# A change to a kernel

A Trainium2 kernel in Tile. Each change is traced through the code before it is run; then its result is given, and at the end why.

## The inputs

From the reference program:

~~~python
D_MODEL = 1024
BATCH = 1
SEQ = 512
DEPTH = 2
DEC_BATCH = 1
DEC_SEQ = 512
PAST_LEN = 128
RET_WIDTH = D_MODEL // 2
RET_HEADS = 4
RET_HEAD_DIM = RET_WIDTH // RET_HEADS
HY_WIDTH = D_MODEL // 4
POOL_WIDTH = D_MODEL // 4
POOL_GROUPS = 4
POOL_GROUP_DIM = POOL_WIDTH // POOL_GROUPS
POOL_WINDOWS = (2, 4, 8, 16)
IN_WIDTH = 4 * RET_WIDTH + 3 * HY_WIDTH + POOL_WIDTH
CHUNK = 128
ROPE_THETA = 10000.0
HY_ORDER = 2
HY_EMB_BANDS = 16
HY_EMB_DIM = 1 + 2 * HY_EMB_BANDS
HY_FILTER_HIDDEN = 64
HY_MIN_DECAY = math.log(1e-2) / 1.5
HY_MAX_DECAY = math.log(1e-2) / 0.3
D_FF = 2816
PLE_DIM = 256
EPS = 1e-6
kernel_name = "hybrid_retention_hyena_pool_encoder"
~~~

The reference program's inputs, by name, type and shape:

~~~text
x_prompt: float32 [1, 512, 1024]
x_sample: float32 [1, 512, 1024]
p_prompt: float32 [2, 1, 512, 256]
p_sample: float32 [2, 1, 512, 256]
norm_mix: float32 [2, 1024]
w_in: float32 [2, 1024, 3072]
ret_decay_fwd: float32 [2, 4]
ret_decay_bwd: float32 [2, 4]
ret_gn: float32 [2, 512]
hy_short_conv: float32 [2, 3, 768]
hy_w1: float32 [2, 33, 64]
hy_b1: float32 [2, 64]
hy_freq: float32 [2, 64]
hy_w2: float32 [2, 64, 64]
hy_b2: float32 [2, 64]
hy_w3: float32 [2, 64, 1024]
hy_bias: float32 [2, 2, 256]
pool_w: float32 [2, 4, 64, 64]
pool_scale: float32 [2, 256]
w_out: float32 [2, 1024, 1024]
norm_ffn: float32 [2, 1024]
ffn_w_up: float32 [2, 1024, 5632]
ffn_conv: float32 [2, 3, 2816]
ffn_w_down: float32 [2, 2816, 1024]
ple_w: float32 [2, 256, 1024]
ple_gate_w: float32 [2, 1024, 1024]
ple_norm: float32 [2, 1024]
norm_final: float32 [1024]
~~~

## The kernel

This version passes the check below. Parts that the changes do not touch are left out, as marked.

~~~python
from contextlib import ExitStack
import numpy as np
import concourse.bass as bass
import concourse.tile as tile
from concourse import mybir
from concourse._compat import with_exitstack
F32 = mybir.dt.float32
F16 = mybir.dt.float16
I32 = mybir.dt.int32
ACTF = mybir.ActivationFunctionType
ALU = mybir.AluOpType
PSUM = bass.MemoryType.PSUM
DRAM = bass.MemoryType.DRAM
T = 512
DM = 1024
NB = DM // 128
DEPTH = 2
HEADS = 4
DFF = 2816
NPAIR = DFF // 128
THIRDS = [(0, 8), (8, 15), (15, 22)]
HYW = 256
EPS = 1e-6
WS = 64.0
QS = 8.0
PS = 8.0
VS = 4.0
MIXS = 16.0
FFS = 8.0
RS = 64.0
LAG = 5
LAT = {
    "cs": (0.9, 8.0),
    "h": (0.0, 8.0),
    "pool": (0.0, 11.0),
    "fold": (0.0, 6.0),
    "tok": (0.9, 4.0),
# ... lines 38 to 43 left out
    "x": (0, 3.0),
    "act": (0, 2.5),
    "xs": (0.0, 1.0),
    "e": (0.0, 3.0),
    "xf": (0.0, 4.0),
}
AHEAD = 2
V_NMIX, V_NFFN, V_PLE, V_GN, V_HYC, V_FC, V_PSC, V_LGF, V_LGB, V_END = 0, 8, 16, 24, 28, 46, 112, 114, 118, 122
def tile_order():
    names = ["v00", "v01", "v10", "v11"]
    for h, more in enumerate((["hy0", "hy1", "hy2", "hy3"], ["hy4", "hy5", "pl0"], ["pl1"], [])):
        names += [f"q{h}", f"k{h}", f"g{h}"] + more
    names += [f"o{m}" for m in range(NB)]
    for t, (a, b) in enumerate(THIRDS):
        for j in range(a, b):
            names += [f"fg{j}", f"fu{j}"]
        names += [f"d{t}_{m}" for m in range(NB)]
    names += ["p0", "p1"]
    names += [f"s{m}" for m in range(NB)]
    return names
TILES = tile_order()
TILE_AT = {n: i for i, n in enumerate(TILES)}
NT = len(TILES)
class Trunk:
    def __init__(self, ctx, tc, io, dbg=None, depth=DEPTH):
        self.tc, self.nc, self.io, self.dbg, self.depth = tc, tc.nc, io, dbg or {}, depth
        pool = lambda name, bufs, **k: ctx.enter_context(tc.tile_pool(name=name, bufs=bufs, **k))
        self.cp = pool("const", 1)
        self.wr = pool("wraw", 3)
        self.wp = pool("wsplit", LAG + AHEAD + 2)
        self.gp = pool("gen", 62)
        self.pp = pool("pad", 4)
        self.dp = pool("decay", 2)
        self.sp = pool("stat", 12)
        self.ps = pool("psum", 8, space=PSUM)
        self.dr = pool("dram", 1, space=DRAM)
        self.wt = {}
        self.wnext = 0
    def g(self, shape=(128, T), dt=F32, name="g"):
        return self.gp.tile(list(shape), dt, tag="g", name=name)
    def bank(self, shape=(128, T), dt=F32, name="ps"):
        return self.ps.tile(list(shape), dt, tag="ps", name=name)
    def act(self, out, in_, func=ACTF.Copy, **k):
        return self.nc.scalar.activation(out=out, in_=in_, func=func, **k)
    def stt(self, out, in0, scalar, in1, op0=ALU.mult, op1=ALU.add):
        return self.nc.vector.scalar_tensor_tensor(out=out, in0=in0, scalar=scalar, in1=in1, op0=op0, op1=op1)
    def tt(self, out, in0, in1, op, eng=None):
        return (eng or self.nc.vector).tensor_tensor(out=out, in0=in0, in1=in1, op=op)
    def ts(self, out, in0, s1, s2=None, op0=ALU.mult, op1=None, eng=None):
        k = {} if op1 is None else {"op1": op1}
        return (eng or self.nc.vector).tensor_scalar(out=out, in0=in0, scalar1=s1, scalar2=s2, op0=op0, **k)
    def load(self, out, in_):
        self.nc.sync.dma_start(out=out, in_=in_)
    def store(self, out, in_):
        self.nc.scalar.dma_start(out=out, in_=in_)
    def split(self, hi, lo, src, scale=1.0):
        self.act(hi, src, scale=scale)
        if isinstance(scale, float) and scale == 1.0:
            self.tt(lo, src, hi, ALU.subtract)
        else:
            self.stt(lo, src, scale, hi, ALU.mult, ALU.subtract)
    def dump(self, name, ap):
        if name in self.dbg:
            self.nc.sync.dma_start(out=self.dbg[name], in_=ap)
    def prep(self, upto):
        total = self.depth * NT
        while self.wnext < min(upto + 1, total):
            i = self.wnext
            name = TILES[i % NT]
            n = 1024
            if name[0] == "d":
                a, b = THIRDS[int(name[1])]
                n = (b - a) * 128
            raw = self.wr.tile([128, 1024], F32, tag="wraw", name="wraw")
            spl = self.wp.tile([128, 2, 1024], F16, tag="wspl", name="wspl")
            self.nc.sync.dma_start(out=raw[:, :n], in_=self.io["w"][i][:, :n])
            self.split(spl[:, 0, :n], spl[:, 1, :n], raw[:, :n], WS)
            self.wt[i] = spl
            self.wnext += 1
    def weight(self, layer, name, s):
        i = layer * NT + TILE_AT[name]
        self.pos[s] = i
        self.prep(i + AHEAD)
        return self.wt[i]
    def mm3(self, out, w, xs, n=8, order=None):
        order = list(order or range(n))
        wv = w[:, :, 0:n * 128].rearrange("p l (k f) -> p l k f", k=n)
        for i, kb in enumerate(order):
            first, last = i == 0, i == len(order) - 1
            x = xs[kb]
            self.nc.tensor.matmul(out, wv[:, 0, kb, :], x[:, 0], start=first, stop=False)
            self.nc.tensor.matmul(out, wv[:, 0, kb, :], x[:, 1], start=False, stop=False)
            self.nc.tensor.matmul(out, wv[:, 1, kb, :], x[:, 0], start=False, stop=last)
    def pass3(self, out, lh, ll, rh, rl, first, last):
        self.nc.tensor.matmul(out, lh, rh, start=first, stop=False)
        self.nc.tensor.matmul(out, lh, rl, start=False, stop=False)
        self.nc.tensor.matmul(out, ll, rh, start=False, stop=last)
    def rsqrt(self, src, n, scale):
        st = lambda dt, nm: self.sp.tile([128, 16], dt, tag="st", name=nm)[:, :n]
# ... lines 143 to 148 left out
        for _ in range(3):
# ... lines 150 to 152 left out
        return yf
    def sumsq(self, acc, x, scale=1.0, eng=None):
        sq = self.g(name="sq")
        self.act(sq, x, ACTF.Square, scale=scale)
        if acc is None:
            return sq
        new = self.g(name="acc")
        self.tt(new, acc, sq, ALU.add, eng)
        return new
    def load_first(self):
        nc, cp, io = self.nc, self.cp, self.io
        self.ident = cp.tile([128, 128], F32, name="ident")
        self.ident16 = cp.tile([128, 128], F16, name="ident16")
        self.ones = cp.tile([128, 128], F32, name="ones")
        nc.vector.memset(self.ones, 1.0)
        self.ones16 = cp.tile([128, 128], F16, name="ones16")
        nc.vector.memset(self.ones16, 1.0 / RS)
        self.load(self.ident, io["ident"])
        nc.vector.tensor_copy(self.ident16, self.ident)
        self.rope = cp.tile([128, 2, T], F32, name="rope")
    def consts(self):
        nc, cp, io = self.nc, self.cp, self.io
        self.vec, self.fcw, self.hcw, self.pscale, self.gns = [], [], [], [], []
        for l in range(self.depth):
            v = cp.tile([128, V_END], F32, name=f"vec{l}")
            self.load(v, io["vec"][l])
            f = cp.tile([128, 108], F32, name=f"scaled{l}")
            self.ts(f[:, 0:18], v[:, V_HYC:V_HYC + 18], 1.0 / WS)
            self.ts(f[:, 18:84], v[:, V_FC:V_FC + 66], 1.0 / WS)
            self.ts(f[:, 84:86], v[:, V_PSC:V_PSC + 2], MIXS)
            self.ts(f[:, 86:90], v[:, V_GN:V_GN + 4], MIXS / (PS * VS))
            self.vec.append(v)
            self.hcw.append(f[:, 0:18])
            self.fcw.append(f[:, 18:84])
            self.pscale.append(f[:, 84:86])
            self.gns.append(f[:, 86:90])
        self.nfin = cp.tile([128, NB], F32, name="nfin")
        self.load(self.nfin, io["nfin"])
        self.ddec = self.dr.tile([self.depth, HEADS, 128, 896], F32, name="ddec")
        self.xsp = self.dr.tile([2, NB, 128, T], F32, name="xsp")
    def log_sigmoid(self, out, x, n):
        st = lambda nm: self.sp.tile([128, 16], F32, tag="st", name=nm)[:, :n]
        ax, y, s, z, p = st("ax"), st("yy"), st("ss"), st("zz"), st("pp")
        self.ts(ax, x, -1.0)
        self.tt(ax, ax, x, ALU.min)
        self.act(y, ax, ACTF.Exp)
        self.ts(z, y, 2.0, None, ALU.add)
        self.nc.vector.reciprocal(out=z, in_=z)
        self.tt(s, y, z, ALU.mult)
        self.tt(z, s, s, ALU.mult)
        nc_ = [2.0 / (2 * k + 1) for k in range(9)]
        self.ts(p, z, nc_[8], nc_[7], ALU.mult, ALU.add)
        for k in range(6, -1, -1):
            self.tt(p, p, z, ALU.mult)
            self.ts(p, p, nc_[k], None, ALU.add)
        self.tt(p, p, s, ALU.mult)
        self.ts(ax, x, 0.0, None, ALU.min)
        self.tt(out, ax, p, ALU.subtract)
    def decay_thread(self, l, ev):
        nc, io = self.nc, self.io
        dpm = [[self.g(name="dpm")[:, 0:448] for _ in range(2)] for _ in range(2)]
        for c in range(2):
            for k in range(2):
                self.load(dpm[c][k], io["dpm"][:, k, c * 448:(c + 1) * 448])
        lg = self.cp.tile([128, 8], F32, name=f"lg{l}")
        self.log_sigmoid(lg, self.vec[l][:, V_LGF:V_LGF + 8], 8)
        yield 0.0, 4.0
        for h in range(HEADS):
            for c in range(2):
                d = self.g(name="dect")[:, 0:448]
                self.ts(d, dpm[c][1], lg[:, 4 + h:5 + h])
                self.stt(d, dpm[c][0], lg[:, h:h + 1], d)
                self.act(d, d, ACTF.Exp)
                self.store(out=self.ddec[l, h][:, c * 448:(c + 1) * 448], in_=d)
            yield 0.0, 8.0
# ... lines 228 to 230 left out
        c1 = 6.28125
# ... lines 232 to 241 left out
    def filter_thread(self, l, ev):
        nc, io = self.nc, self.io
# ... lines 244 to 268 left out
        S = [self.g([128, 2, HYW], name=f"fs{j}") for j in range(4)]
        D = [self.g([128, 2, HYW], name=f"fd{j}") for j in range(4)]
# ... lines 271 to 302 left out
        for k in range(2):
            for dst, X, op in ((sa, S, ALU.add), (sb, S, ALU.subtract), (da, D, ALU.add), (db, D, ALU.subtract)):
                t = self.g(name="fold")
                self.tt(t, fl(X[k]), fl(X[k + 2]), op, nc.gpsimd if k else None)
                dst.append(t)
        sa1 = self.g(name="fold1")
# ... lines 309 to 311 left out
        nc.vector.tensor_copy(da[0][0:1, :], fl(D[2])[0:1, :])
        use = [("r", 0, sa), ("r", 1, [sa1, sa[1]]), ("n", 0, sa), ("r", 2, sb), ("r", 3, sb),
               ("i", 0, db), ("i", 1, db), ("i", 2, da), ("i", 3, da)]
        self.kr, self.kd, self.kn = [None] * 4, [None] * 4, None
        mats = []
        for i, (kind, pr, src) in enumerate(use):
            while len(mats) < min(i + 3, len(use)):
                m = self.g([128, 2, 128], name="fmat")
                self.load(m, io["fdft"][len(mats)])
                mats.append(m)
            m = mats[i]
            p = self.bank(name="fp")
            for k in range(2):
                nc.tensor.matmul(p, m[:, k, :], src[k], start=k == 0, stop=k == 1)
            kt = self.g(name="khat")
            self.tt(kt, p, rec, ALU.mult)
            if kind != "i":
                self.tt(kt, kt, bias, ALU.add, nc.gpsimd)
            if kind == "r":
                self.kr[pr] = kt
            elif kind == "n":
                self.kn = kt
            else:
                self.kd[pr] = kt
            yield 1.75, 2.0
        ev.set()
    def conv3(self, p, w, j, n):
        c = self.g(name="conv")
        self.act(c, p, ACTF.Copy, scale=w[:, n + j:n + j + 1])
        self.stt(c[:, 1:T], p[:, 0:T - 1], w[:, j:j + 1], c[:, 1:T])
        self.stt(c[:, 0:T - 1], p[:, 1:T], w[:, 2 * n + j:2 * n + j + 1], c[:, 0:T - 1])
        return c
    def fold(self, c):
        ab = self.g([128, 2, 256], name="ab")
        self.tt(ab[:, 0], c[:, 0:256], c[:, 511:255:-1], ALU.add)
        self.tt(ab[:, 1], c[:, 0:256], c[:, 511:255:-1], ALU.subtract)
        s = self.g([128, 2, 2, 256], F16, name="abs")
        self.split(s[:, 0], s[:, 1], ab)
        return s
    def to_tokens(self, s):
        out = []
        for kb in range(2):
            p = self.bank([128, 2, 2, HYW], F16, name="tp")
            for ab in range(2):
                for hl in range(2):
                    for cb in range(2):
                        self.nc.tensor.transpose(p[:, ab, hl, cb * 128:(cb + 1) * 128],
                                                 s[cb][:, hl, ab, kb * 128:(kb + 1) * 128], self.ident16)
            u = self.g([128, 2, 2, HYW], F16, name="u")
            self.act(u, p)
            out.append(u)
        return out
    def spectrum(self, u, o, pr):
        nc = self.nc
        par, fb = pr // 2, pr % 2
        p = self.bank([128, 2, HYW], name="sp")
        for cs in range(2):
            ab = (par + cs) % 2
            fw = self.fwd[par * 2 + cs]
            for kb in range(2):
                self.pass3(p[:, cs], fw[:, kb, 0, fb * 128:(fb + 1) * 128], fw[:, kb, 1, fb * 128:(fb + 1) * 128],
                           u[kb][:, ab, 0], u[kb][:, ab, 1], kb == 0, kb == 1)
        kr = self.kr[pr][:, o * HYW:(o + 1) * HYW]
        kd = self.kd[pr][:, o * HYW:(o + 1) * HYW]
        bc = lambda a: a.rearrange("p (o c) -> p o c", o=1).to_broadcast([128, 2, HYW])
        t1 = self.g([128, 2, HYW], name="t1")
        t2 = self.g([128, 2, HYW], name="t2")
        if pr == 0:
            self.tt(t1[:, 0], p[:, 0], kr, ALU.mult)
            self.tt(t1[:, 1], p[:, 1], self.kn[:, o * HYW:(o + 1) * HYW], ALU.mult)
        else:
            self.tt(t1, p, bc(kr), ALU.mult)
        self.tt(t2, p, bc(kd), ALU.mult)
        self.tt(t1[:, 0], t1[:, 0], t2[:, 1], ALU.subtract)
        self.tt(t1[:, 1], t1[:, 1], t2[:, 0], ALU.add, nc.gpsimd)
        yt = self.g([128, 2, 2, HYW], F16, name="yt")
        self.split(yt[:, 0], yt[:, 1], t1)
        return yt
    def inverse(self, y, cb):
# ... lines 391 to 401 left out
        qs = self.g(name="qs")[:, 0:256]
        self.act(qs, p[:, 1], scale=1.0 / 512)
        out = self.g(name="yv")
        self.stt(out[:, 0:256], p[:, 0], 1.0 / 512, qs, ALU.mult, ALU.add)
        self.stt(out[:, 511:255:-1], p[:, 0], 1.0 / 512, qs, ALU.mult, ALU.subtract)
        return out
    def load_dft(self):
        self.fwd, self.inv = [], []
        for i in range(4):
            f = self.g([128, 2, 2, 256], F16, name="fwd")
            self.load(f, self.io["dft_f"][i])
            self.fwd.append(f)
        for i in range(4):
            f = self.g([128, 2, 2, 256], F16, name="inv")
            self.load(f, self.io["dft_i"][i])
            self.inv.append(f)
    def pooling(self, p, b, rc):
        nc = self.nc
        gq = nc.gpsimd
        pad = lambda nm: self.pp.tile([128, 528], F32, tag="pad", name=nm)
# ... lines 422 to 440 left out
    def rotate(self, p):
        sw = self.g(name="sw")
        self.act(sw[0:64, :], p[64:128, :])
        self.act(sw[64:128, :], p[0:64, :])
        t = self.g(name="rt")
        self.tt(t, p, self.rope[:, 0], ALU.mult)
        self.tt(sw, sw, self.rope[:, 1], ALU.mult, self.nc.gpsimd)
        self.tt(t, t, sw, ALU.add, self.nc.gpsimd)
        r = self.g([128, 2, T], F16, name="qk")
        self.split(r[:, 0], r[:, 1], t)
        return r
    def values(self, l, hf, h, s, tp, out):
# ... lines 453 to 461 left out
        mu = self.sp.tile([128, 16], F32, tag="st", name="mu")[:, 0:4]
# ... lines 463 to 469 left out
    def norm_steps(self, acc, scale, out):
        nc = self.nc
        cs = self.bank(name="cs")
        for b in range(4):
            nc.tensor.matmul(cs[:, b:b + 1], acc[:, b * 128:(b + 1) * 128], self.ones[:, 0:1], start=True, stop=True)
        r = self.rsqrt(cs[:, 0:4], 4, scale)
        rh = self.sp.tile([128, 16], F16, tag="st", name="rh")[:, 0:4]
        rl = self.sp.tile([128, 16], F32, tag="st", name="rl")[:, 0:4]
        self.ts(rh, r, RS)
        self.stt(rl, r, RS, rh, ALU.mult, ALU.subtract)
        dg = self.g([128, 2, T], F16, name="dg")
        for b in range(4):
            self.ts(dg[:, 0, b * 128:(b + 1) * 128], self.ident16, r[:, b:b + 1], RS, ALU.mult, ALU.mult)
            self.ts(dg[:, 1, b * 128:(b + 1) * 128], self.ident16, rl[:, b:b + 1])
        yield LAT["cs"]
        rb = self.bank(name="rb")
        nc.tensor.matmul(rb, self.ones16, dg[:, 0], start=True, stop=False)
        nc.tensor.matmul(rb, self.ones16, dg[:, 1], start=False, stop=True)
        out.append(rb)
        yield 0.44, 0.0
    def h_steps(self, s, x, acc, gain, h):
        out = []
        self.threads[s].urgent = True
        yield from self.norm_steps(acc, 1.0 / DM, out)
        for m in range(NB):
            t = self.g(name="hn")
            self.stt(t, x[m], gain[:, m:m + 1], out[0], ALU.mult, ALU.mult)
            hm = self.g([128, 2, T], F16, name="h")
            self.act(hm[:, 0], t)
            self.tt(hm[:, 1], t, hm[:, 0], ALU.subtract, self.nc.gpsimd if m % 2 else None)
            h.append(hm)
        yield LAT["h"]
        self.threads[s].urgent = False
    def pool_thread(self, l, b, m, u, pw, mix, ev):
        yield LAT["pool"]
        q = self.bank(name="pq")
        self.nc.tensor.matmul(q, pw, m, start=True, stop=True)
        out = self.g([128, 2, T], F16, name="mixp")
        self.split(out[:, 0], out[:, 1], q, self.pscale[l][:, b:b + 1])
        mix[6 + b] = out
        yield 0.86, 2.0
        ev.set()
    def hyena_thread(self, hy, evs, mix, ev):
        yield evs[0:2]
        ab = [self.fold(hy[cb]) for cb in range(2)]
        yield LAT["fold"]
        for o in range(2):
            u = self.to_tokens(ab)
            yield LAT["tok"]
            if o == 0:
                yield [self.khat_ev]
            y = []
            for pr in range(4):
                y.append(self.spectrum(u, o, pr))
                yield 1.3, (0.0 if pr < 3 else LAT["spec"][1])
            if o == 0:
                yield evs[2:4]
            else:
                yield evs[4:6]
            ab = []
            for cb in range(2):
                z = self.inverse(y, cb)
                if o == 0:
                    self.tt(z, z, hy[2 + cb], ALU.mult)
                    ab.append(self.fold(z))
                else:
                    mx = self.g([128, 2, T], F16, name="mixh")
                    self.stt(z, z, MIXS, hy[4 + cb], ALU.mult, ALU.mult)
                    self.split(mx[:, 0], mx[:, 1], z)
                    mix[4 + cb] = mx
                yield 2.6, (0.0 if cb == 0 else LAT["inv"][1])
        ev.set()
    def head_thread(self, l, hd, qk, v, sg, dec, mix, ev):
        yield LAT["qk"]
        pt = []
        for kb in range(4):
# ... lines 546 to 556 left out
        for kb in range(4):
# ... lines 558 to 561 left out
        self.act(sq, p, ACTF.Square, scale=1.0 / (PS * VS))
# ... lines 563 to 570 left out
        mix[hd] = mx
        yield LAT["mixr"]
        ev.set()
    def main_thread(self, s):
        nc, io = self.nc, self.io
        me = self.threads[s]
        x = []
        acc = None
# ... lines 579 to 587 left out
        for l in range(self.depth):
# ... lines 589 to 597 left out
            for name in TILES[:TILE_AT["o0"]]:
                if name[0] == "v":
                    if name[2] == "0":
                        v.append([])
                        for tp in range(2):
                            self.values(l, int(name[1]), h, s, tp, v[-1])
                            yield 5.2, 0.0
                    continue
                p = self._proj(l, name, h, s)
                if name[:2] == "hy":
                    if name == "hy0" and s == 0:
                        self.load_dft()
                    j = int(name[2])
                    hy.append(self.conv3(p, hw, j, 6))
                    yield 5.15, 0.0
                    hev[j].set(self.clock + 3.0)
                    if j == 0:
                        done.append(Event())
                        self.spawn(self.hyena_thread(hy, hev, mix, done[-1]))
                elif name[:2] == "pl":
                    b = int(name[2])
                    if b == 0:
                        pw = self.g(name="poolw")
                        self.load(pw[:, 0:256], io["poolw"][l])
                    rc = self.g(name="rc")
                    self.load(rc, io["rcnt"][b])
                    m = self.pooling(p, b, rc)
                    yield 5.15, 0.0
                    done.append(Event())
                    self.spawn(self.pool_thread(l, b, m, None, pw[:, b * 128:(b + 1) * 128], mix, done[-1]))
                elif name[0] == "q":
# ... lines 629 to 633 left out
                else:
                    hd = int(name[1])
                    sg = self.g(name="sg")
                    self.act(sg, p, ACTF.Sigmoid, scale=1.0 / WS)
                    self.stt(sg, p, 1.0 / WS, sg, ALU.mult, ALU.mult)
                    dec = self.dp.tile([128, 896], F32, tag="dec", name="dec")
                    nc.sync.dma_start(out=dec, in_=self.ddec[l, hd])
                    yield 5.15, 0.0
                    done.append(Event())
                    self.spawn(self.head_thread(l, hd, qk, v, sg, dec, mix, done[-1]))
            h = None
            yield done
            src = io["x"] if l == 0 else self.xsp
            x = []
            acc = None
            for m in range(NB):
                t = self.g(name="x")
                self.load(t, src[s, m])
                p = self._proj(l, f"o{m}", mix, s)
                self.stt(t, p, 1.0 / (WS * MIXS), t)
                acc = self.sumsq(acc, t)
                x.append(t)
                me.urgent = m == 7
                yield 5.15, (0.0 if m < 7 else LAT["x"][1])
            mix = None
            h = []
            yield from self.h_steps(s, x, acc, vec[:, V_NFFN:V_NFFN + NB], h)
            fcw = self.fcw[l]
            for ti, (a, b) in enumerate(THIRDS):
                acts = []
                for j in range(a, b):
                    c = self.conv3(self._proj(l, f"fg{j}", h, s), fcw, j, NPAIR)
                    self.act(c, c, ACTF.Gelu_apprx_tanh)
                    yield 5.15, 0.0
                    p = self._proj(l, f"fu{j}", h, s)
                    self.stt(c, p, FFS / WS, c, ALU.mult, ALU.mult)
                    at = self.g([128, 2, T], F16, name="at")
                    self.split(at[:, 0], at[:, 1], c)
                    acts.append(at)
                    yield 5.15, (0.0 if j < b - 1 else LAT["act"][1])
                if ti == 2:
                    h = None
                    pe = []
                    for k in range(2):
                        t = self.g(name="pin")
                        self.load(t, io["p"][l, s, k])
                        q = self.g([128, 2, T], F16, name="psp")
                        self.split(q[:, 0], q[:, 1], t)
                        pe.append(q)
                for m in range(NB):
                    p = self._proj(l, f"d{ti}_{m}", acts, s, n=b - a)
                    self.stt(x[m], p, 1.0 / (WS * FFS), x[m])
                    yield 0.645 * (b - a), 0.0
                if ti == 1 and s == 1 and l + 1 < self.depth:
                    self.khat_ev = Event()
                    self.spawn(self.filter_thread(l + 1, self.khat_ev))
            acts = None
            xs = []
            for m in range(NB):
                t = self.g([128, 2, T], F16, name="xs")
                self.split(t[:, 0], t[:, 1], x[m])
                xs.append(t)
            yield LAT["xs"]
            e = []
            acc = None
            for m in range(NB):
                w = self.weight(l, f"p{m // 4}", s)[:, :, (m % 4) * 256:(m % 4 + 1) * 256]
                p = self.bank(name="pe")
# ... lines 702 to 710 left out
            for m in range(NB):
# ... lines 712 to 720 left out
                if l + 1 < self.depth:
                    self.store(out=self.xsp[s, m], in_=x[m])
            e = xs = None
            me.urgent = True
            yield LAT["xf"]
        out = []
        yield from self.norm_steps(acc, 1.0 / DM, out)
        for m in range(NB):
            t = self.g(name="out")
            self.stt(t, x[m], self.nfin[:, m:m + 1], out[0], ALU.mult, ALU.mult)
            nc.sync.dma_start(out=io["y"][s, m], in_=t)
    def ple_thread(self, e, acc, vec, ev):
        yield LAT["e"]
        out = []
        yield from self.norm_steps(acc, 1.0 / DM, out)
        for m in range(NB):
            self.stt(e[m], e[m], vec[:, V_PLE + m:V_PLE + m + 1], out[0], ALU.mult, ALU.mult)
        yield 0.0, 1.0
        ev.set()
    def spawn(self, gen):
        t = Thread(gen, len(self.threads))
        t.ready = self.clock
        self.threads.append(t)
        return t
    def schedule(self, mains):
        for t in mains:
            t.main = True
        while True:
            live = [t for t in self.threads if not t.over]
            if not live:
                return
            able = []
            for t in live:
                if t.wait is not None:
                    if any(e.time is None for e in t.wait):
                        continue
                    t.ready = max([t.ready] + [e.time for e in t.wait])
                    t.wait = None
                if t is mains[0] and not mains[1].over and self.pos[0] - self.pos[1] >= LAG:
                    continue
                able.append(t)
            now = [t for t in able if t.ready <= self.clock + 0.05]
            if not now:
                first = min(t.ready for t in able)
                now = [t for t in able if t.ready <= first + 0.05]
            now.sort(key=lambda t: (t.main and not t.urgent, t.at))
            t = now[0]
            self.clock = max(self.clock, t.ready)
            t.step(self)
    def _proj(self, l, nm, h, s, n=8):
        p = self.bank(name=nm)
        self.mm3(p, self.weight(l, nm, s), h, n=n)
        return p
    def run(self):
        self.threads = []
        self.clock = 0.0
        self.pos = [0, 0]
        self.khat_ev = Event()
        a = self.spawn(self.main_thread(0))
        b = self.spawn(self.main_thread(1))
        self.load_first()
        a.step(self)
        a.step(self)
        self.consts()
        f = self.spawn(self.filter_thread(0, self.khat_ev))
        f.step(self)
        f.ready = 18.0
        self.prep(1)
        b.step(self)
        b.ready = 24.0
        b.urgent = True
        self.load(self.rope, self.io["rope"])
        self.clock = 0.0
        for l in range(self.depth):
            self.spawn(self.decay_thread(l, None)).ready = 45.0 + 400.0 * l
        self.schedule([a, b])
class Event:
    def __init__(self):
        self.time = None
        self.owner = None
    def set(self, time=None):
        self.time = Thread.now if time is None else time
class Thread:
    now = 0.0
    def __init__(self, gen, at):
        self.gen, self.at, self.ready, self.wait, self.over, self.main = gen, at, 0.0, None, False, False
        self.urgent = False
    def step(self, k):
        Thread.now = max(self.ready, k.clock)
        try:
            r = next(self.gen)
        except StopIteration:
            self.over = True
            return
        if isinstance(r, list):
            self.wait = list(r)
        else:
            k.clock += r[0]
            self.ready = k.clock + r[1]
@with_exitstack
def trunk_kernel(ctx: ExitStack, tc: tile.TileContext, io, dbg=None, depth=DEPTH):
    k = Trunk(ctx, tc, io, dbg, depth)
    with tc.manual_schedule(engines={mybir.EngineType.PE, mybir.EngineType.SP}):
        k.run()
def _parts(a):
    hi = a.astype(np.float16)
    lo = (a - hi.astype(np.float64)).astype(np.float16)
    return hi, lo
# ... lines 829 to 832 left out
    half = 64
# ... lines 834 to 879 left out
    for kind, pr in (("r", 0), ("r", 1), ("n", 0), ("r", 2), ("r", 3), ("i", 0), ("i", 1), ("i", 2), ("i", 3)):
# ... lines 881 to 890 left out
def pack(inp, depth=DEPTH):
# ... lines 892 to 899 left out
    def put(l, name, m):
        k = m.shape[0] // 128
        v = m.reshape(k, 128, m.shape[1]).transpose(1, 0, 2).reshape(128, -1)
        w[l, TILE_AT[name], :, :v.shape[1]] = v
    for l in range(depth):
# ... lines 905 to 907 left out
        for j in range(2):
# ... lines 909 to 911 left out
            for m in range(4):
                w[l, TILE_AT[f"p{j}"], :, m * 256:(m + 1) * 256] = (
                    a["ple_w"][l][:, (j * 4 + m) * 128:(j * 4 + m + 1) * 128].reshape(2, 128, 128).transpose(1, 0, 2).reshape(128, 256))
        for h in range(HEADS):
# ... lines 916 to 918 left out
        for m in range(NB):
            c = slice(m * 128, (m + 1) * 128)
            put(l, f"o{m}", a["w_out"][l][:, c])
            put(l, f"s{m}", a["ple_gate_w"][l][:, c])
            for t, (k0, k1) in enumerate(THIRDS):
                put(l, f"d{t}_{m}", a["ffn_w_down"][l][k0 * 128:k1 * 128, c])
        for j in range(NPAIR):
            put(l, f"fg{j}", a["ffn_w_up"][l][:, j * 128:(j + 1) * 128])
            put(l, f"fu{j}", a["ffn_w_up"][l][:, DFF + j * 128:DFF + (j + 1) * 128])
    out["w"] = w.reshape(depth * NT, 128, 1024)
    col = lambda v: v.reshape(-1, 128).T
    vec = np.zeros((depth, 128, V_END), f4)
    fw = np.zeros((depth, 64, 132), f4)
    pw = np.zeros((depth, 128, 256), f4)
    for l in range(depth):
        vec[l, :, V_NMIX:V_NMIX + 8] = col(a["norm_mix"][l])
# ... lines 935 to 954 left out
def kernel(**inputs):
# ... lines 956 to 958 left out
    arrays, io = {}, {}
    for name, v in pack(inputs).items():
        arrays[f"in_{name}"] = v
        io[name] = nc.dram_tensor(f"in_{name}", v.shape, mybir.dt.from_np(v.dtype), kind="ExternalInput").ap()
    io["y"] = nc.dram_tensor("out_y", (2, NB, 128, T), F32, kind="ExternalOutput").ap()
# ... lines 964 to 969 left out
~~~

## The check

Each version is built for the chip and then run in the instruction-level simulator with its race detector on. The run must end, and the outputs must be finite and agree with the reference within bounds. A version can fail by a data race, a semaphore race, a deadlock, NaN or inf, wrong values, a read of memory that it has not written, or a refusal by the build. The simulator fills memory that was never written with NaN and refuses most reads of bytes that still belong to an earlier tile. Tile gives a tile its slot at its first write; tiles of one tag take their slots in the order in which the code first writes them, while other ready work may be reordered; a deadlock over slots is found when the kernel is built. The race detector takes semaphore waits and drains, with what follows from them, as order. Queue order serves between TensorE's matmuls and transposes, except in the row-tile case below; on another engine it does not order a compute instruction's write after an earlier compute instruction's read, whatever the distance. It also counts as data races, when nothing orders them, two engines on one PSUM bank and 32-partition quadrant, reads included; two matmuls from different row tiles of one tiling mode into one bank and quadrant; and two Pool instructions in which different Q7 cores both read or both write the same 16 partitions, the cores being counted from each operand's start partition. A wait on an engine's compute instruction covers its earlier compute instructions. Most reads of SBUF or PSUM bytes last written under another tensor's name are refused, padding included.

## Change 1, to the kernel above

~~~diff
--- before.py
+++ after.py
@@ -18,7 +18,7 @@
 HEADS = 4
 DFF = 2816
 NPAIR = DFF // 128
-THIRDS = [(0, 8), (8, 15), (15, 22)]
+PARTS = [(0, 6), (6, 12), (12, 17), (17, 22)]
 HYW = 256
 EPS = 1e-6
 WS = 64.0
@@ -29,6 +29,7 @@
 FFS = 8.0
 RS = 64.0
 LAG = 5
+PLAIN = 2
 LAT = {
     "cs": (0.9, 8.0),
     "h": (0.0, 8.0),
@@ -47,38 +48,60 @@
     "e": (0.0, 3.0),
     "xf": (0.0, 4.0),
 }
-AHEAD = 2
+AHEAD = 21.0
+WBUFS = 9
 V_NMIX, V_NFFN, V_PLE, V_GN, V_HYC, V_FC, V_PSC, V_LGF, V_LGB, V_END = 0, 8, 16, 24, 28, 46, 112, 114, 118, 122
 def tile_order():
     names = ["v00", "v01", "v10", "v11"]
     for h, more in enumerate((["hy0", "hy1", "hy2", "hy3"], ["hy4", "hy5", "pl0"], ["pl1"], [])):
         names += [f"q{h}", f"k{h}", f"g{h}"] + more
     names += [f"o{m}" for m in range(NB)]
-    for t, (a, b) in enumerate(THIRDS):
-        for j in range(a, b):
-            names += [f"fg{j}", f"fu{j}"]
-        names += [f"d{t}_{m}" for m in range(NB)]
-    names += ["p0", "p1"]
-    names += [f"s{m}" for m in range(NB)]
-    return names
-TILES = tile_order()
+    for j in range(PLAIN):
+        names += [f"fg{j}", f"fu{j}"]
+    tiles, steps = list(names), list(names)
+    for j in range(PLAIN, NPAIR):
+        tiles += [f"fg{j}", f"fu{j}"]
+        seven = [f"f{j}.{q}" for q in range(7)]
+        if j == PLAIN:
+            steps += seven
+        else:
+            last = steps.pop(cut)
+            steps[cut:cut] = [seven[0], last, seven[1], seven[2]]
+            steps += seven[3:]
+        cut = len(steps) - 1
+        for t, (a, b) in enumerate(PARTS):
+            if j == b - 1:
+                ds = [f"d{t}_{m}" for m in range(NB)]
+                tiles += ds
+                steps += ds
+    more = ["p0", "p1"] + [f"s{m}" for m in range(NB)]
+    return tiles + more, steps + more
+def step_time(name):
+    if "." in name:
+        return 2.58
+    if name[0] == "d":
+        a, b = PARTS[int(name[1])]
+        return 1.29 * (b - a)
+    return 10.3
+TILES, STEPS = tile_order()
 TILE_AT = {n: i for i, n in enumerate(TILES)}
-NT = len(TILES)
+STEP_AT = {n: i for i, n in enumerate(STEPS)}
+NT, NS = len(TILES), len(STEPS)
 class Trunk:
     def __init__(self, ctx, tc, io, dbg=None, depth=DEPTH):
         self.tc, self.nc, self.io, self.dbg, self.depth = tc, tc.nc, io, dbg or {}, depth
         pool = lambda name, bufs, **k: ctx.enter_context(tc.tile_pool(name=name, bufs=bufs, **k))
         self.cp = pool("const", 1)
-        self.wr = pool("wraw", 3)
-        self.wp = pool("wsplit", LAG + AHEAD + 2)
-        self.gp = pool("gen", 62)
+        self.wr = pool("wraw", 4)
+        self.wp = pool("wsplit", WBUFS)
+        self.gp = pool("gen", 64)
         self.pp = pool("pad", 4)
         self.dp = pool("decay", 2)
         self.sp = pool("stat", 12)
         self.ps = pool("psum", 8, space=PSUM)
         self.dr = pool("dram", 1, space=DRAM)
         self.wt = {}
-        self.wnext = 0
+        self.plan_weights()
     def g(self, shape=(128, T), dt=F32, name="g"):
         return self.gp.tile(list(shape), dt, tag="g", name=name)
     def bank(self, shape=(128, T), dt=F32, name="ps"):
@@ -105,26 +128,88 @@
     def dump(self, name, ap):
         if name in self.dbg:
             self.nc.sync.dma_start(out=self.dbg[name], in_=ap)
-    def prep(self, upto):
-        total = self.depth * NT
-        while self.wnext < min(upto + 1, total):
-            i = self.wnext
-            name = TILES[i % NT]
-            n = 1024
-            if name[0] == "d":
-                a, b = THIRDS[int(name[1])]
-                n = (b - a) * 128
-            raw = self.wr.tile([128, 1024], F32, tag="wraw", name="wraw")
-            spl = self.wp.tile([128, 2, 1024], F16, tag="wspl", name="wspl")
-            self.nc.sync.dma_start(out=raw[:, :n], in_=self.io["w"][i][:, :n])
-            self.split(spl[:, 0, :n], spl[:, 1, :n], raw[:, :n], WS)
-            self.wt[i] = spl
-            self.wnext += 1
-    def weight(self, layer, name, s):
-        i = layer * NT + TILE_AT[name]
-        self.pos[s] = i
-        self.prep(i + AHEAD)
-        return self.wt[i]
+    def plan_weights(self):
+        self.pieces, self.need, self.at = [], [], []
+        clock, wants = 0.0, []
+        for i in range(self.depth * NS):
+            l, name = divmod(i, NS)
+            name = STEPS[name]
+            j, _, q = name.partition(".")
+            if not q:
+                self.pieces.append((self.piece_tile, l, name))
+                wants.append(self.pieces[-1])
+            else:
+                if q == "0":
+                    at = len(self.pieces) - (5 if self.pieces[-1][0] == self.piece_pair else 0)
+                    self.pieces.insert(at, (self.piece_load, l, j))
+                    self.pieces += [(self.piece_pair, l, j, k) for k in range(7)]
+                wants.append((self.piece_pair, l, j, (0, 2, 3, 4, 5, 6, 6)[int(q)]))
+            self.at.append(clock)
+            clock += step_time(name)
+        where = {p[1:]: k for k, p in enumerate(self.pieces)}
+        for w in wants:
+            self.need.append(max(self.need[-1:] + [where[w[1:]] + 1]))
+        self.wnext = 0
+        self.live = []
+    def room(self):
+        here = min(self.pos)
+        self.live = [u for u in self.live if u >= here]
+        return len(self.live) < WBUFS
+    def prep(self, i):
+        while self.wnext < self.need[i]:
+            assert self.room()
+            self.piece()
+        k = i
+        while k + 1 < len(self.at) and self.at[k + 1] <= self.at[i] + AHEAD:
+            k += 1
+        while self.wnext < self.need[k] and self.room():
+            self.piece()
+    def piece(self):
+        p = self.pieces[self.wnext]
+        p[0](*p[1:])
+        self.wnext += 1
+    def wtile(self, l, last):
+        self.live.append(l * NS + STEP_AT[last])
+        return self.wp.tile([128, 2, 1024], F16, tag="wspl", name="wspl")
+    def raw(self, l, name):
+        n = 1024
+        if name[0] == "d":
+            a, b = PARTS[int(name[1])]
+            n = (b - a) * 128
+        raw = self.wr.tile([128, 1024], F32, tag="wraw", name="wraw")
+        self.load(raw[:, :n], self.io["w"][l * NT + TILE_AT[name]][:, :n])
+        return raw, n
+    def piece_tile(self, l, name):
+        raw, n = self.raw(l, name)
+        spl = self.wtile(l, name)
+        self.split(spl[:, 0, :n], spl[:, 1, :n], raw[:, :n], WS)
+        self.wt[l, name] = spl
+    def piece_load(self, l, j):
+        self.wt[l, j] = [self.raw(l, "fg" + j[1:])[0], self.raw(l, "fu" + j[1:])[0]]
+    def piece_pair(self, l, j, k):
+        g, u = self.wt[l, j]
+        a11, a12, a21, a22 = g[:, 0:512], g[:, 512:1024], u[:, 0:512], u[:, 512:1024]
+        if k in (0, 1, 3, 5):
+            self.wt[l, j, k] = self.wtile(l, f"{j}.{(1, 6, 3, 5)[(0, 1, 3, 5).index(k)]}")
+        t, half, q, src = ((0, 0, 0, a11), (1, 0, 6, a22), (0, 1, 1, a22), (3, 0, 2, a12), (3, 1, 3, a11),
+                           (5, 0, 4, a12), (5, 1, 5, a21))[k]
+        gq = self.nc.gpsimd
+        if k == 2:
+            self.tt(a22, a21, a22, ALU.add, gq)
+            self.tt(a21, a11, a21, ALU.subtract, gq)
+        elif k == 4:
+            self.tt(a11, a22, a11, ALU.subtract, gq)
+        elif k == 5:
+            self.tt(a12, a12, a11, ALU.subtract, gq)
+        w = self.wt[l, j, t][:, :, half * 512:half * 512 + 512]
+        self.split(w[:, 0], w[:, 1], src, WS)
+        self.wt[l, f"{j}.{q}"] = w
+    def weight(self, l, name, *ss):
+        i = l * NS + STEP_AT[name]
+        for s in ss:
+            self.pos[s] = i
+        self.prep(i)
+        return self.wt[l, name]
     def mm3(self, out, w, xs, n=8, order=None):
         order = list(order or range(n))
         wv = w[:, :, 0:n * 128].rearrange("p l (k f) -> p l k f", k=n)
@@ -487,7 +572,7 @@
         nc.tensor.matmul(rb, self.ones16, dg[:, 1], start=False, stop=True)
         out.append(rb)
         yield 0.44, 0.0
-    def h_steps(self, s, x, acc, gain, h):
+    def h_steps(self, s, x, acc, gain, h, keep=None):
         out = []
         self.threads[s].urgent = True
         yield from self.norm_steps(acc, 1.0 / DM, out)
@@ -498,6 +583,8 @@
             self.act(hm[:, 0], t)
             self.tt(hm[:, 1], t, hm[:, 0], ALU.subtract, self.nc.gpsimd if m % 2 else None)
             h.append(hm)
+            if keep is not None:
+                keep.append(t)
         yield LAT["h"]
         self.threads[s].urgent = False
     def pool_thread(self, l, b, m, u, pw, mix, ev):
@@ -657,36 +744,37 @@
                 yield 5.15, (0.0 if m < 7 else LAT["x"][1])
             mix = None
             h = []
-            yield from self.h_steps(s, x, acc, vec[:, V_NFFN:V_NFFN + NB], h)
-            fcw = self.fcw[l]
-            for ti, (a, b) in enumerate(THIRDS):
-                acts = []
-                for j in range(a, b):
-                    c = self.conv3(self._proj(l, f"fg{j}", h, s), fcw, j, NPAIR)
-                    self.act(c, c, ACTF.Gelu_apprx_tanh)
-                    yield 5.15, 0.0
-                    p = self._proj(l, f"fu{j}", h, s)
-                    self.stt(c, p, FFS / WS, c, ALU.mult, ALU.mult)
-                    at = self.g([128, 2, T], F16, name="at")
-                    self.split(at[:, 0], at[:, 1], c)
-                    acts.append(at)
-                    yield 5.15, (0.0 if j < b - 1 else LAT["act"][1])
-                if ti == 2:
-                    h = None
-                    pe = []
-                    for k in range(2):
-                        t = self.g(name="pin")
-                        self.load(t, io["p"][l, s, k])
-                        q = self.g([128, 2, T], F16, name="psp")
-                        self.split(q[:, 0], q[:, 1], t)
-                        pe.append(q)
-                for m in range(NB):
-                    p = self._proj(l, f"d{ti}_{m}", acts, s, n=b - a)
-                    self.stt(x[m], p, 1.0 / (WS * FFS), x[m])
-                    yield 0.645 * (b - a), 0.0
-                if ti == 1 and s == 1 and l + 1 < self.depth:
-                    self.khat_ev = Event()
-                    self.spawn(self.filter_thread(l + 1, self.khat_ev))
+            f = self.ffn[l]
+            yield from self.h_steps(s, x, acc, vec[:, V_NFFN:V_NFFN + NB], h, f.hn[s])
+            f.h[s], f.x[s] = h, x
+            if s == 1:
+                self.ffn_sums(f)
+            for j in range(PLAIN):
+                c = self.conv3(self._proj(l, f"fg{j}", h, s), self.fcw[l], j, NPAIR)
+                self.act(c, c, ACTF.Gelu_apprx_tanh)
+                yield 5.15, 0.0
+                self.gated(f, s, c, self._proj(l, f"fu{j}", h, s))
+                c = None
+                yield 5.15, 0.0
+            h = None
+            if s == 0:
+                yield [f.done]
+            else:
+                yield from self.ffn_joint(l, f)
+                f.done.set(self.clock)
+                yield 0.0, 0.0
+            acts, t = f.acts[s], len(PARTS) - 1
+            f.acts[s] = None
+            pe = []
+            for k in range(2):
+                pin = self.g(name="pin")
+                self.load(pin, io["p"][l, s, k])
+                q = self.g([128, 2, T], F16, name="psp")
+                self.split(q[:, 0], q[:, 1], pin)
+                pe.append(q)
+            for m in range(NB):
+                self.down(l, t, m, s, acts, x)
+                yield 0.645 * len(acts), 0.0
             acts = None
             xs = []
             for m in range(NB):
@@ -729,6 +817,101 @@
             t = self.g(name="out")
             self.stt(t, x[m], self.nfin[:, m:m + 1], out[0], ALU.mult, ALU.mult)
             nc.sync.dma_start(out=io["y"][s, m], in_=t)
+    def gated(self, f, s, c, up):
+        self.stt(c, up, FFS / WS, c, ALU.mult, ALU.mult)
+        at = self.g([128, 2, T], F16, name="at")
+        self.split(at[:, 0], at[:, 1], c)
+        f.acts[s].append(at)
+    def ffn_sums(self, f):
+        (a, b), gq = f.hn, self.nc.gpsimd
+        f.sums = [[], [], [], []]
+        def part(i, t):
+            o = self.g([128, 2, T], F16, name="hs")
+            self.split(o[:, 0], o[:, 1], t)
+            f.sums[i].append(o)
+        for k in range(4):
+            self.tt(a[k], b[k], a[k], ALU.subtract, gq if k % 2 else None)
+            part(0, a[k])
+        for k in range(4):
+            self.tt(b[k], b[k + 4], b[k], ALU.subtract, gq)
+            self.tt(b[k + 4], b[k + 4], a[k], ALU.subtract)
+            part(1, b[k + 4])
+        for k in range(4):
+            part(2, b[k])
+        for k in range(4):
+            self.tt(a[k + 4], a[k + 4], b[k + 4], ALU.subtract, gq)
+            part(3, a[k + 4])
+        f.hn = None
+    def down(self, l, t, m, s, acts, x):
+        p = self._proj(l, f"d{t}_{m}", acts, s, n=len(acts))
+        self.stt(x[m], p, 1.0 / (WS * FFS), x[m])
+    def ffn_joint(self, l, f):
+        nc, fcw = self.nc, self.fcw[l]
+        b11, b21, b22 = f.h[0][0:4], f.h[0][4:8], f.h[1][4:8]
+        t1, t2, t3, t4 = f.sums
+        f.h = f.sums = None
+        right = (b11, t1, b21, t2, b22, t3, t4)
+        state = {}
+        first = STEP_AT[f"f{PLAIN}.0"]
+        end = STEP_AT[f"d{len(PARTS) - 1}_0"]
+        for name in STEPS[first:end]:
+            if name[0] == "d":
+                t, m = int(name[1]), int(name[3:])
+                for s in range(2):
+                    if m == 0:
+                        f.down[s], f.acts[s] = f.acts[s], f.acts[s][PARTS[t][1] - PARTS[t][0]:]
+                    self.weight(l, name, 0, 1)
+                    self.down(l, t, m, s, f.down[s][:PARTS[t][1] - PARTS[t][0]], f.x[s])
+                    if m == NB - 1:
+                        f.down[s] = None
+                yield 1.29 * (PARTS[t][1] - PARTS[t][0]), 0.0
+                if (t, m) == (1, NB - 1) and l + 1 < self.depth:
+                    self.khat_ev = Event()
+                    self.spawn(self.filter_thread(l + 1, self.khat_ev))
+                continue
+            j, q = name[1:].split(".")
+            j, q = int(j), int(q)
+            w = self.weight(l, name, 0, 1)
+            st = state.setdefault(j, {})
+            if q in (0, 1, 2):
+                st["XYZ"[q]] = self.bank(name="f" + "xyz"[q])
+            p = st["XYZXYXX"[q]]
+            self.product(p, w, right[q], q < 3)
+            if q == 0:
+                st["r1"] = self.g(name="r1")
+                self.act(st["r1"], p)
+            elif q == 1:
+                st["r5"] = self.g(name="r5")
+                self.act(st["r5"], p)
+            elif q == 2:
+                self.tt(st["r1"], p, st["r1"], ALU.add)
+                st["c0"] = self.conv3(st.pop("r1"), fcw, j, NPAIR)
+                self.act(st["c0"], st["c0"], ACTF.Gelu_apprx_tanh)
+                del st["Z"]
+            elif q == 3:
+                st["r2"] = self.g(name="r2")
+                self.act(st["r2"], p)
+            elif q == 4:
+                self.tt(st["r2"], p, st["r2"], ALU.add)
+                st["c1"] = self.conv3(st.pop("r2"), fcw, j, NPAIR)
+                self.act(st["c1"], st["c1"], ACTF.Gelu_apprx_tanh)
+                del st["Y"]
+            elif q == 5:
+                self.tt(st["r5"], p, st["r5"], ALU.add)
+                self.gated(f, 1, st.pop("c1"), st.pop("r5"))
+            else:
+                self.gated(f, 0, st.pop("c0"), p)
+                del state[j]
+            st = p = None
+            yield 2.58, 0.0
+    def product(self, out, w, xs, first):
+        for kb in range(4):
+            wh, wl = (w[:, i, kb * 128:(kb + 1) * 128] for i in range(2))
+            mm = lambda a, b, start=False, stop=False: self.nc.tensor.matmul(
+                out, a, b, start=start, stop=stop, skip_group_check=not first)
+            mm(wh, xs[kb][:, 0], start=first and kb == 0)
+            mm(wh, xs[kb][:, 1])
+            mm(wl, xs[kb][:, 0], stop=kb == 3)
     def ple_thread(self, e, acc, vec, ev):
         yield LAT["e"]
         out = []
@@ -776,6 +959,7 @@
         self.clock = 0.0
         self.pos = [0, 0]
         self.khat_ev = Event()
+        self.ffn = [Ffn() for _ in range(self.depth)]
         a = self.spawn(self.main_thread(0))
         b = self.spawn(self.main_thread(1))
         self.load_first()
@@ -785,7 +969,7 @@
         f = self.spawn(self.filter_thread(0, self.khat_ev))
         f.step(self)
         f.ready = 18.0
-        self.prep(1)
+        self.prep(0)
         b.step(self)
         b.ready = 24.0
         b.urgent = True
@@ -794,6 +978,10 @@
         for l in range(self.depth):
             self.spawn(self.decay_thread(l, None)).ready = 45.0 + 400.0 * l
         self.schedule([a, b])
+class Ffn:
+    def __init__(self):
+        self.h, self.x, self.hn, self.sums = [None, None], [None, None], [[], []], None
+        self.acts, self.down, self.done = [[], []], [None, None], Event()
 class Event:
     def __init__(self):
         self.time = None
@@ -920,7 +1108,7 @@
             c = slice(m * 128, (m + 1) * 128)
             put(l, f"o{m}", a["w_out"][l][:, c])
             put(l, f"s{m}", a["ple_gate_w"][l][:, c])
-            for t, (k0, k1) in enumerate(THIRDS):
+            for t, (k0, k1) in enumerate(PARTS):
                 put(l, f"d{t}_{m}", a["ffn_w_down"][l][k0 * 128:k1 * 128, c])
         for j in range(NPAIR):
             put(l, f"fg{j}", a["ffn_w_up"][l][:, j * 128:(j + 1) * 128])
~~~

### Trace

1. The hunks, in order.
   - `THIRDS` becomes `PARTS` = (0,6),(6,12),(12,17),(17,22). `PLAIN = 2`, `AHEAD = 21.0` and `WBUFS = 9` are set.
   - `tile_order` returns tiles and steps. Each pair j from 2 to 21 has seven steps `f{j}.0..6`, from pair 3 on interleaved with the previous pair.
   - Pools: `wraw` goes 3 to 4, `gen` 62 to 64, `wsplit` stays at 5+2+2 = 9.
   - `plan_weights`, `room`, `prep` and the `piece_*` methods replace the old `prep`. They write tags `wraw` and `wspl`.
   - `h_steps` keeps its fp32 `hn` tiles.
   - `main_thread` runs two plain pairs per sequence. Then thread 0 waits on `f.done` while thread 1 runs `ffn_joint`.
   - `ffn_sums`, `down`, `ffn_joint` and `product` are new. They use tag `g` and PSUM tag `ps`.
   - `Ffn`, `self.ffn` and `prep(0)` are added, and `pack` uses `PARTS`.

2. Step order. For j = 6, `last = steps.pop(cut)` removes `f5.6`, and the insertion gives f5.5, f6.0, f5.6, f6.1, f6.2, d0_0..d0_7, f6.3. Is `acts` complete at d0_0? Both lists hold plain 0 and 1 plus j = 2..5, six each. `gated(f, 0, ...)` for j = 5 runs at f5.6, before d0. The same holds at d1 (six each) and d2 (five each); d3 finds the remaining five. Closed.

3. Weight tiles. Pieces k = 0, 1, 3, 5 open tiles whose last uses are q = 1, 6, 3, 5, matching `(1, 6, 3, 5)`. At d0_0, pair 6 holds three live tiles and d0_0 is a fourth, under 9, so `assert self.room()` holds. In the plain part a lag of 5 keeps six live. `room` drops a tile only when `min(self.pos)` is past its last step, so, `v00` and `v10` apart, its matmuls are already emitted. Closed.

4. Raw tiles. `piece_load` of pair j+1 is inserted before the last five pieces of pair j, so two pairs, or four raws, are live, against 4 slots. The next load comes after `k = 6` of the older pair. Closed.

5. Thread order. Could thread 1 reach `ffn_sums` before thread 0 fills `f.hn[0]`, or the joint loop before thread 0's plain pairs? The sort key prefers the lower `at` when both are ready, and thread 0 is urgent in `h_steps`. The lag rule stops thread 0 only when it is 5 ahead; from o7 to fu1 is 4. Closed on the printed lines.

6. PSUM. `X` takes q = 0, 3, 5, 6, with `start` only at q 0; `Y` takes q 1, 4; `Z` takes q 2. Each `bank` is its own 2 KiB tile. The Trainium skill's PSUM page says the written bits stay set until another matmul with `first_mm` covers that bank and quadrant, and that a synchronised read mid-accumulation is allowed. The later products therefore add. Closed.

7. SBUF space in bytes per partition: wraw 4×4096 = 16384, wsplit 9×4096 = 36864, gen 64×2048 = 131072, pad 4×2112 = 8448, decay 2×3584 = 7168, stat 12×64 = 768. That is 200704. The printed constants are ident 512, ident16 256, ones 512, ones16 256, rope 4096, vec 976, scaled 864, nfin 32, lg 64 = 7568. The total is 208272. The Trainium skill's SBUF page gives about 208 KiB usable, leaving about 4,500. Constants in omitted lines are not visible; the printed sum fits.

8. Slots of tag `g` at the sums. Before `ffn_sums` there are 16 x, 16 h and 16 hn tiles, or 48. The first loop adds four sums, giving 52. The second frees `a[k]` as it allocates; the third and fourth peak at 53. Two acts of thread 0, one conv tile and the layer 1 decay thread's four dpm tiles and one dect bring about 61. Under 64, so this place closes.

9. Slots at the first down part of layer 0, step f5.6. Held: 16 x, and `right` = seven lists of four = 28, together 44. Acts are 6 + 5, plus c0 of j = 5, r1 of j = 6 and the new `at`: 44 + 11 + 3 = 58. The layer 0 khat tiles have had their last reader. Closed.

10. After d1_7 with l = 0, `self.spawn(self.filter_thread(l + 1, ...))` runs. It is not a main thread, so it sorts first when ready. It leaves `kr` (4), `kd` (4) and `kn` (1), each `kt = self.g(name="khat")`: 9 slots that layer 1's `spectrum` reads, after this whole FFN. Does the count still fit at d2? From f12.3 to f16.6 there are about 33 main steps of 2.58, some 85 units of clock, besides the filter's own. Its nine last steps wait only 2.0 each. Its early yields lie in omitted lines; if it is still in its nine-product loop it holds 11 or more slots, not fewer.

11. Count at f16.6, in code order, after f17.0:
   - x: 16, read by d2.
   - `right`: 28, read again by pairs 17 to 21.
   - khat: 9, read in layer 1.
   - acts of sequence 1, j = 12..16: 5, read by d2.
   - acts of sequence 0, j = 12..15: 4, read by d2.
   - c0 of j = 16: 1, read by the split in this step.
   - r1 of j = 17, written at f17.0: 1, read at f17.2.

   The sum is 64. Then `gated(f, 0, st.pop("c0"), p)` allocates `at`, the 65th, first written by `self.act(hi, src, ...)`.

12. Can any of the 64 be freed before that write? c0 is the source of the split that needs the slot. r1 is last read by `conv3` at f17.2, whose output `c` is a later tile of the same tag and cannot be first written ahead of `at`. The acts and x wait for d2, whose matmuls need this same `at`. `right` frees only in pair 21, and PE order is fixed by `manual_schedule`. khat frees in layer 1. So the slot waits on work that waits on the slot.

13. Does the count overstate? At d2_0 the standing set alone is 16 + 28 + 9 + 10, plus c0 and r5 of j = 17: 65 again, independent of r1. In the old order, the third part held 16 x, 16 h, 9 khat, at most 14 acts and a few scratch tiles, about 58 of 62, which fits. The joint form adds 12 standing tiles but only two slots. Part 3 peaks at 63, at f20.4.

14. Weighing: weights, PSUM groups, thread order and printed space close. The `g` tag runs one slot short at f16.6 of layer 0, in a cycle found when the kernel is built, before any value is compared. The remaining doubt is the filter's omitted early yields: a much slower filter would hold fewer slots there. The forecast is a deadlock over `gen` slots.

Verdict before the run: it deadlocks (chance of passing: 14 in 100).

### Result

The version deadlocked.

~~~text
DeadlockException: Deadlock detected!
Tile conv_7988 (needed by I-7989, InstActivation from kernel.py::110) is waiting for a slot of tag 'g' of pool 'gen' (bufs=64); all of that tag's slots are held by at_7495, at_7537, at_7670, at_7722, at_7840, at_7892, bias_7444, conv_7940, fd0_7634, fd1_7635, fd2_7636, fd3_7637, fdec_7641, fs0_7630, fs1_7631, fs2_7632, fs3_7633, ftot_7638, h_4699, h_4704, h_4709, h_4714, h_4719, h_4724, h_4729, h_4734, h_4977, h_4982, h_4987, h_4992, hs_5046, hs_5050, hs_5054, hs_5058, hs_5063, hs_5068, hs_5073, hs_5078, hs_5081, hs_5084, hs_5087, hs_5090, hs_5094, hs_5098, hs_5102, hs_5106, r2_7971, r5_7921,  [cut]
If the tiles on a line above must be live at the same time, raise bufs= for their tag or give some of them another tag.
  line 1152, in kernel: with tile.TileContext(nc) as tc:
~~~

## Trying a fix

Steps 10 to 14 blame the right spawn but miss the place. `conv_7988`, beside `r2_7971`, `r5_7921` and `conv_7940`, is the output of `conv3` at q = 4; six `at` tiles are pairs 12 to 14, so the step is f15.4. The filter is still building: `bias`, four `fs`, four `fd`, `fdec` and `ftot` hold 11 slots before any khat exists. Add 12 `h`, 16 `hs`, 6 `at`, c0, r2 and r5: 48 printed. The message is cut; the 16 x tiles, still due in d2, make 64. `right` frees only in pair 21, behind this convolution on PE. The spawn after d1_7 set it off. `gen` cannot grow by enough, so one cure is to start the filter after the joint part. The end of sequence 1's layer also avoids xs and e.

~~~diff
--- before.py
+++ after.py
@@ -810,4 +810,7 @@
                     self.store(out=self.xsp[s, m], in_=x[m])
             e = xs = None
+            if s == 1 and l + 1 < self.depth:
+                self.khat_ev = Event()
+                self.spawn(self.filter_thread(l + 1, self.khat_ev))
             me.urgent = True
             yield LAT["xf"]
@@ -866,7 +869,4 @@
                         f.down[s] = None
                 yield 1.29 * (PARTS[t][1] - PARTS[t][0]), 0.0
-                if (t, m) == (1, NB - 1) and l + 1 < self.depth:
-                    self.khat_ev = Event()
-                    self.spawn(self.filter_thread(l + 1, self.khat_ev))
                 continue
             j, q = name[1:].split(".")
~~~

The joint part loses the filter's 11 slots, and the last down part, xs and e run without khat. `LAG` holds sequence 0 before hy0 until sequence 1 is in layer 1, so the new `khat_ev` exists before `hyena_thread` reads it. The filter then overlaps the opening of layer 1 much as it does in layer 0, which fitted 62 slots with a decay thread as well. The risk is a later `gen` peak there, or a hidden fault in omitted lines. Chance of passing: 77 in 100.

The patched version passed the check.

The run confirms that moving the spawn ends the shortage and that the opening of layer 1 holds the filter; the version was not run on a chip. The patch cures the fault for the check. It gives up the filter's overlap with the rest of layer 0. The forecast's "with a decay thread as well" holds on the printed lines: the filter starts at 18.0 and its nine last yields alone carry it past 45.0, where the layer 0 decay thread is ready.

## Why change 1 failed

First writes within tag `g` go in code order, as stated with the check. The filter's working tiles wait for readers whose outputs, such as `t = self.g(name="fold")`, or, for `ftot`, whose other inputs, need later slots of the same tag, so they cannot free before the stuck `conv`. For the `fs`, `fd` and `bias` tiles such readers are printed; the readers of `fdec` and `ftot` lie in left-out lines. Before the change the filter also started ahead of the last part, but beside two sequences' 16 `h` and no sums, instead of the 28 tiles of `right`.

On a chip. The build stops while the instructions are being ordered, so no program exists and nothing reaches a chip.

The trace in hindsight. The shortage of `gen` slots was right, but the holders and the place were wrong. What decided it and holds is step 10's spawn after d1_7 and step 11's 28 `right` tiles beside it.

Step 11's "khat: 9, read in layer 1" is false: the list, in name order, goes from `hs` straight to `r2` with no `khat`, and the filter is still at its working tiles.

Step 14's "one slot short at f16.6" is false: the stop is at f15.4. Its "a much slower filter would hold fewer slots there" is false too: 11 against 9.

Step 10 guessed the filter's progress from left-out yields. Step 13's "65 again" at d2_0 counts the same nine `khat`, at a step that the build did not reach. The build passed the point that step 8 counted. Step 4's place for `piece_load` does not hold for pairs 7, 13 and 18: the last piece is then a `piece_tile` of a down part, so the load goes to the end of the list. The bound of four raws is not harmed by it.

To carry over. When a change adds tiles to a shared tag or lengthens their lives, count the slots at each stage of any thread that runs beside it, its working tiles as well as its final results. Where first writes go in code order, a holder whose next reader needs a later slot of that tag cannot free its own for a first write that comes before that slot.
